# A change to a kernel

A Trainium2 kernel in Tile. Each change is traced through the code before it is run; then its result is given, and at the end why.

## The inputs

From the reference program:

~~~python
D_MODEL = 1024
BATCH = 1
SEQ = 256
DEPTH = 1
DEC_BATCH = 8
DEC_SEQ = 8
PAST_LEN = 2048
PAGE_SIZE = 128
N_META = 16
C_CONV = D_MODEL
CONF_W = 31
D_INNER = 2 * D_MODEL
M_HEADDIM = 64
M_HEADS = D_INNER // M_HEADDIM
M_GROUPS = 8
HPG = M_HEADS // M_GROUPS
M_STATE = 128
M_CONV_W = 4
CONV_DIM = D_INNER + 2 * M_GROUPS * M_STATE
SSD_CHUNK = 128
N_IN = 2 * C_CONV + D_INNER + CONV_DIM + M_HEADS + 2 * D_MODEL
PEER_HEADS = 8
N_KEYS = 128
N_EXPERTS = N_KEYS * N_KEYS
PEER_TOPK = 16
D_KEY = 256
PEER_BLOCK = 256
EPS = 1e-6
kernel_name = "hybrid_conformer_ssd_peer_step"
~~~

The reference program's inputs, by name, type and shape:

~~~text
x_prompt: float32 [1, 256, 1024]
x_sample: float32 [8, 8, 1024]
cache_conf: float32 [1, 8, 30, 1024]
cache_mconv: float32 [1, 8, 3, 4096]
state_ssm: float32 [1, 8, 32, 64, 128]
meta_tokens: float32 [16, 1024]
norm1_w: float32 [1, 1024]
w_in: float32 [1, 1024, 10272]
b_in: float32 [1, 10272]
conf_dw_w: float32 [1, 31, 1024]
conf_dw_b: float32 [1, 1024]
conf_ln_g: float32 [1, 1024]
conf_ln_b: float32 [1, 1024]
w_conf_out: float32 [1, 1024, 1024]
b_conf_out: float32 [1, 1024]
m_conv_w: float32 [1, 4, 4096]
m_conv_b: float32 [1, 4096]
dt_bias: float32 [1, 32]
A_log: float32 [1, 32]
D_skip: float32 [1, 32]
m_norm_w: float32 [1, 2048]
w_m_out: float32 [1, 2048, 1024]
w_o: float32 [1, 1024, 1024]
norm2_w: float32 [1, 1024]
peer_w_q: float32 [1, 1024, 2048]
peer_keys: float32 [1, 8, 2, 128, 128]
peer_u: float32 [1, 16384, 1024]
peer_v: float32 [1, 16384, 1024]
final_norm_w: float32 [1024]
~~~

## The kernel

This version passes the check below. Parts that the changes do not touch are left out, as marked.

~~~python
from contextlib import ExitStack
import numpy as np
import concourse.bass as bass
import concourse.tile as tile
from concourse import mybir
F32 = mybir.dt.float32
F32R = mybir.dt.float32r
BF = mybir.dt.bfloat16
F16 = mybir.dt.float16
I32 = mybir.dt.int32
U32 = mybir.dt.uint32
AF = mybir.ActivationFunctionType
OP = mybir.AluOpType
AX = mybir.AxisListType
D = 1024
KD = 8
TP = 272
NQ = 8
TS = 8
PJ = 512
T = TP + NQ * TS
# ... lines 22 to 28 left out
TILES = ((256, 80), (0, 128), (128, 128))
OTILES = ((256, 64), (0, 128), (128, 128))
PH = 8
NK = 128
# ... lines 33 to 35 left out
NGAT = 128
NX = 8
XQ = 128 // max(NX, 1)
ND = T2 - NGAT - NX
# ... lines 40 to 42 left out
HG = 4
# ... lines 44 to 48 left out
PW = 2
SB = 84
# ... lines 51 to 53 left out
LM = (0.05, 0.05, 0.1, 0.5, 0.999)
# ... lines 55 to 62 left out
PLACE = (42, 55)
LASTP = 126
XW = 70
# ... lines 66 to 87 left out
NCST = _cst_layout()
NCK = CST["segs"][0]
NCM = CST["tri"][0]
# ... lines 91 to 126 left out
    for t0 in (0, 128):
        m[:, t0:t0 + 128] = np.where(i[:, None] <= i[None, :], 0.0, -1e30)
    return m
def body(tc, ia, oa, stop=None):
    nc = tc.nc
    with ExitStack() as top:
        cp = top.enter_context(tc.tile_pool(name="cp", bufs=1))
        ps = top.enter_context(tc.tile_pool(name="ps", bufs=1, space=bass.MemoryType.PSUM))
# ... lines 135 to 137 left out
        xp = xs.enter_context(tc.tile_pool(name="xp", bufs=1, side=RIGHT))
        order = [None]
        pin = [True]
        def mm(*a_, **kw):
            i_ = nc.tensor.matmul(*a_, **kw)
            if pin[0]:
                tc.keep_in_program_order(i_)
        def tr(*a_):
            i_ = nc.tensor.transpose(*a_)
            if pin[0]:
                tc.keep_in_program_order(i_)
        def chain(i_):
            if order[0] is not None:
                tc.add_manual_dep(i_.ins, order[0], mybir.DependencyInfo(mybir.DependencyClass.NoSync,
                                                                         mybir.DependencyReason.DATA),
                                  reason="table order")
            order[0] = i_.ins.name
        chain(nc.scalar.preload_act_table_set("natural_log_exp_and_others"))
        xT = xp.tile([128, KD, T], F32, name="xT")
# ... lines 157 to 164 left out
        def V(name, j):
            o, n = VEC[name]
            return vec[:, o + j:o + j + 1]
# ... lines 168 to 173 left out
        ident = C("ident")
        ones = C("ones")
        def act(out, in_, f, **kw):
            i_ = nc.scalar.activation(out, in_, f, **kw)
            chain(i_)
            return i_
        def pj(name="pj"):
            return ps.tile([128, PJ], F32, name=name, tag="pj", bufs=3)[:, :T]
# ... lines 182 to 195 left out
        def split(h, l, src, on_pool=False, on_dve=False):
            (nc.vector.tensor_copy if on_dve else nc.scalar.copy)(h, src)
            (nc.gpsimd if on_pool else nc.vector).tensor_tensor(l, src, h.bitcast(F32), op=OP.subtract)
        def stack3(dst, src, n, pool, tag):
            w_ = src.shape[-1]
            r_ = pool.tile([128, T], F32, name="s3r", tag=tag, bufs=2)[:n, :w_]
# ... lines 202 to 210 left out
        def proj(out, w, act, first=True, last=True):
# ... lines 212 to 217 left out
            raw = wp.tile([128, KD, 128], F32, name="wraw", bufs=rb[0])
            nc.sync.dma_start(raw, src[i].rearrange("p (k m) -> p k m", m=128))
            h = wp.tile([128, KD, 128], F32R, name="wh", bufs=2)
# ... lines 221 to 226 left out
        lm, nw = [LM[3]], [NW0]
# ... lines 228 to 230 left out
            return ps.tile(shape, F32, name=name, tag="misc", bufs=2)
        wp = top.enter_context(tc.tile_pool(name="wp", bufs=1))
        mix = top.enter_context(ExitStack())
        mp = mix.enter_context(tc.tile_pool(name="mp", bufs=1))
        tp = mix.enter_context(tc.tile_pool(name="tp", bufs=1))
# ... lines 236 to 239 left out
        dp = dt_scope.enter_context(tc.tile_pool(name="dp", bufs=1))
# ... lines 241 to 244 left out
        cstm.append(mp.tile([128, NCM - NCK], F32, name="cstm"))
        cstm.append(dp.tile([128, NCST - NCM], F32, name="cstd"))
# ... lines 247 to 261 left out
        for i in range(3):
            r_ = wp.tile([128, KD, 128], F32, name="wraw", bufs=rb[0])
            nc.sync.dma_start(r_, ia["w_in"][(4, 5, 6)[i]].rearrange("p (k m) -> p k m", m=128))
            raws.append(r_)
            for n_, l_ in (("wh", whs), ("wl", wls)):
                l_.append(wp.tile([128, KD, 128], F32R, name=n_, bufs=2) if i < 2 else
# ... lines 268 to 292 left out
        on, _ = VEC["n1"]
# ... lines 294 to 302 left out
        keep(act(t, t, AF.Exp, scale=-0.5))
# ... lines 304 to 318 left out
        keep(act(e, e, AF.Exp, scale=-1.0))
# ... lines 320 to 333 left out
        ready = [ps.tile([128, PJ], F32, name="pj", tag="pj", bufs=3) for _ in range(3)]
# ... lines 335 to 355 left out
            pf = ps.tile([128, PJ], F32, name=name, tag="pj", bufs=3)
# ... lines 357 to 362 left out
        def spread_in(c0, n, src, rows=128, copy=nc.scalar.copy):
# ... lines 364 to 368 left out
        def step_sizes():
# ... lines 370 to 387 left out
            for i, (t0, L) in enumerate(TILES):
# ... lines 389 to 392 left out
                if i == 0:
                    sg = C("seg")
                    for q in range(9):
                        mm(p3[:, q], sg[:, q:q + 1].to_broadcast([128, 128]), dk[:, H:], start=True, stop=True)
# ... lines 397 to 401 left out
            act(wt_, p2[:, :, 1], AF.Exp)
            act(el, p3, AF.Exp)
# ... lines 404 to 412 left out
            keep(nc.vector.tensor_copy(identb, ident))
            fixed.extend((acs3, id3, mneg, identb))
            yield
        MCAT = MC + TP + NQ * (MC + TS)
        CCAT = CC + TP + NQ * (CC + TS)
        def samp(ap):
            return ap.rearrange("p (q c) -> p q c", q=NQ)
        def conv_long(cat, j, dst):
# ... lines 421 to 425 left out
            for w in range(CW):
                wv = V("conf_w", j * CW + w)
                to = dst if w == CW - 1 else acc
                for lo, hi, i_ in ((0, SQ, cat[:, w + NM:w + TP]), (SQ, T2, cs[:, :, w:w + TS])):
# ... lines 430 to 432 left out
                    if w == 0:
                        nc.scalar.activation(o, i_, AF.Identity, scale=wv, bias=V("conf_b", j))
                    else:
                        t = nc.vector.scalar_tensor_tensor(o, i_, wv, a_, op0=OP.mult, op1=OP.add)
                        if before is not None:
                            tc.declare_no_dep(t.ins, before.ins, reason="prompt and sample columns are disjoint")
                        before = t
            tc.cur_priority = at
        def conv_short(cat, j, dst, of):
            n = MCAT - MC
            o = of[:, :n]
            for w in range(MW):
                wv = V("m_w", j * MW + w)
                if w == 0:
                    nc.scalar.activation(o, cat[:, :n], AF.Identity, scale=wv, bias=V("m_b", j))
                else:
                    nc.vector.scalar_tensor_tensor(o, cat[:, w:w + n], wv, o, op0=OP.mult, op1=OP.add)
# ... lines 450 to 453 left out
        def ccopy(o, i):
            return (nc.scalar.copy if lm[0] != LM[3] else nc.gpsimd.tensor_copy)(o, i)
        def cat_fill(cat, hist, cache):
            nc.gpsimd.memset(cat[:, :hist], 0.0)
            cs = samp(cat[:, hist + TP:])
            i_ = ccopy(cs[:, :, :hist], samp(cache))
            if fills[0]:
                fills[0] -= 1
                keep(i_)
# ... lines 463 to 469 left out
        def xbc(g):
            tiles = [pair(F32, "xg"), None]
            def step(c_, j):
# ... lines 473 to 478 left out
                nc.scalar.activation(cpr[:, NM:], p[:, :SQ], AF.Identity, bias=V("b_in", 8 * g + c_))
                nc.scalar.activation(cpr[:, :NM], p[:, T2:], AF.Identity, bias=V("b_in", 8 * g + c_))
                nc.scalar.activation(csm, samp(p[:, SQ:T2]), AF.Identity, bias=V("b_in", 8 * g + c_))
                cat_save(cat, MC, mnew[:, j, :])
                conv_short(cat, j, tiles[c_ // 2][:, c_ % 2, :], pf[:, :MCAT])
            return tiles, [lambda c_=c_, j=j: step(c_, j) for c_, j in enumerate((2 * g, 2 * g + 1, 16 + g, 24 + g))]
        def zproj(g):
            sz = tp.tile([128, 2, T2], F32, name="sz", bufs=2)
            def step(b):
                p = project(8 * g + 6 + b, xo)[:, :T2]
                act(sz[:, b, :], p, AF.Silu, bias=V("b_in", 8 * g + 6 + b))
            return sz, [lambda b=b: step(b) for b in range(2)]
        def conf(j):
            pa = []
            def value():
                pa.append(project(8 * j + 4)[:, :T])
            def gated():
                pb = project(8 * j + 5)[:, :T]
                sg = tp.tile([128, T], F32, name="xnf", bufs=2)
                act(sg, pb, AF.Sigmoid, bias=V("b_in", 8 * j + 5))
# ... lines 499 to 502 left out
                ba, first = V("b_in", 8 * j + 4), (bool if j else keep)
                first(nc.vector.scalar_tensor_tensor(cpr[:, NM:], pa[0][:, :SQ], ba, sg[:, :SQ], op0=OP.add, op1=OP.mult))
                first(nc.vector.scalar_tensor_tensor(cpr[:, :NM], pa[0][:, T2:], ba, sg[:, T2:], op0=OP.add, op1=OP.mult))
                first(nc.vector.scalar_tensor_tensor(csm, samp(pa[0][:, SQ:T2]), ba, samp(sg[:, SQ:T2]), op0=OP.add, op1=OP.mult))
# ... lines 507 to 510 left out
                if 0 < j < G - 1:
                    nc.gpsimd.tensor_tensor(csum, csum, cb[:, j, :T2], op=OP.add)
# ... lines 513 to 518 left out
        def ssd(g, xg, bc, sz):
            BT, CT = bc[:, 0, :], bc[:, 1, :]
            st = sp.tile([128, NQ, 256], F32, name="st", bufs=2)
            nc.sync.dma_start(st, ia["state"][g])
# ... lines 523 to 526 left out
            def decay(r):
                h = 4 * g + r
                pb = ps.tile([128, T], F32, name="pdec", tag="y", bufs=2)[:, :T2]
                mm(pb, id3[:, h:h + 1].to_broadcast([3 * H, 128]), acs3[:, :T2], start=True, stop=False)
                mm(pb, identb, mneg[:, :T2], start=False, stop=True)
                for i, (t0, L) in enumerate(OTILES):
                    act(dec[:, r, t0:t0 + L], pb[:, t0:t0 + L], AF.Exp, bias=acs[i][:, h:h + 1])
            def growth(b):
                pb = ps.tile([128, T], F32, name="pdec", tag="y", bufs=2)[:, :T2]
                for r in range(2):
                    h = 4 * g + 2 * b + r
                    mm(pb[r * 64:(r + 1) * 64], id3[:, h:h + 1].to_broadcast([3 * H, 64]), acs3[:, :T2],
                       start=True, stop=True)
                act(e2[:, b], pb, AF.Exp)
            def decay_b(q):
                return el[:, q, 4 * g:4 * g + 4, None].to_broadcast([128, 4, P])
            def turn(i):
                p = misc([128, 384], "ptr")
                for c_, src in enumerate((xg[:, 0], xg[:, 1], BT)):
                    tr(p[:, c_ * 128:(c_ + 1) * 128], chunk(src, i, c_), ident)
                x_ = sp.tile([128, 384], F32, name=f"xt{i}")
                nc.scalar.copy(x_[:, 256:], p[:, 256:])
                nc.vector.tensor_tensor(r4(x_[:, :256]), r4(p[:, :256]),
                                        dtok[i][:, 4 * g:4 * g + 4, None].to_broadcast([128, 4, P]), op=OP.mult)
                w_ = sp.tile([128, 4, P], F32, name=f"wx{i}")
                nc.gpsimd.tensor_tensor(w_, r4(x_[:, :256]),
                                        wd[i][:, 4 * g:4 * g + 4, None].to_broadcast([128, 4, P]), op=OP.mult)
                xt.append(x_)
                wx.append(w_.rearrange("p r c -> p (r c)"))
            def inner(i):
                t0, L = OTILES[i]
                p = misc([128, 128], "pcb")
                mm(p[:, :L], chunk(BT, i, 2), CT[:, t0:t0 + L], start=True, stop=True)
                dv = dec[:, :, t0:t0 + L]
                nc.vector.tensor_tensor(dv, dv, p[:, None, :L].to_broadcast([128, 4, L]), op=OP.mult)
            def state(i):
# ... lines 563 to 567 left out
                else:
                    nc.gpsimd.tensor_tensor(r4(h_), r4(hs[-1]), decay_b(8 + i), op=OP.mult)
                    nc.vector.tensor_tensor(h_, h_, p, op=OP.add)
                hs.append(h_)
            def running():
                pq = misc([128, 256], "pq")
                for s_ in range(2):
                    for j in range(4):
                        mm(pq[32 * j:32 * j + 32], cz[:, 4 * s_ + j, :], st[:, 4 * s_ + j, :],
                           start=(s_ == 0), stop=(s_ == 1))
                nc.scalar.copy(oq, pq)
                for q in range(NQ):
                    nc.gpsimd.tensor_tensor(r4(st[:, q]), r4(st[:, q]), decay_b(q), op=OP.mult)
            def out(b):
                py = ps.tile([128, T], F32, name="py", tag="y", bufs=2)[:, :T2]
                po = ps.tile([128, T], F32, name="po", tag="y", bufs=2)[:, :T2]
                bs = slice(b * 128, b * 128 + 128)
                for i, (t0, L) in enumerate(OTILES):
                    for r in (2 * b, 2 * b + 1):
                        s = slice((r % 2) * 64, (r % 2) * 64 + 64)
                        mm(py[s, t0:t0 + L], xt[i][:, r * P:(r + 1) * P], dec[:, r, t0:t0 + L],
                                         start=True, stop=True)
                mm(po[:, SQ:], oq[:, bs], C("selq")[:, :S0], start=True, stop=True)
                for i in (1, 2):
                    t0, L = TILES[i]
                    mm(po[:, t0:t0 + L], hs[i - 1][:, bs], CT[:, t0:t0 + L], start=True, stop=True)
                y = xg[:, b, :T2]
                nc.vector.scalar_tensor_tensor(y, y, V("dskip", 2 * g + b), py, op0=OP.mult, op1=OP.add)
                yo = tp.tile([128, T], F32, name="yo", bufs=2)[:, :T2]
                nc.vector.tensor_tensor(yo, po, e2[:, b], op=OP.mult)
                nc.gpsimd.tensor_tensor(y, y, yo, op=OP.add)
                nc.gpsimd.tensor_tensor(y, y, sz[:, b, :], op=OP.mult)
            def update():
                four = [f() for _ in range(2) for f in (
                    lambda: misc([128, 512], "pst2"), lambda: ps.tile([128, PJ], F32, name="pst2", tag="pj", bufs=3))]
                for r in range(2):
                    for s_ in range(4):
                        t_ = slice(32 * s_, 32 * s_ + 32)
                        mm(four[s_][:, r * 256:(r + 1) * 256], Bm[t_, r], wx[0][t_], start=True, stop=True)
                for s_ in (1, 3, 0, 2):
                    sv = st[:, 2 * s_:2 * s_ + 2].rearrange("p q c -> p (q c)")
                    nc.vector.tensor_tensor(sv, sv, four[s_], op=OP.add)
# ... lines 610 to 622 left out
            for s_ in range(2):
                nc.scalar.copy(cz[:, 4 * s_:4 * s_ + 4, 8 * s_:8 * s_ + 8],
                               CT[:, SQ + 32 * s_:SQ + 32 * s_ + 32].rearrange("p (q t) -> p q t", q=4))
# ... lines 626 to 629 left out
            for r in (2, 0, 1):
                nc.scalar.activation(Bm[:, r], xt[0][:, 256:], AF.Copy, scale=C("segs")[:, r:r + 1])
# ... lines 632 to 647 left out
            nc.gpsimd.tensor_tensor(sq[0], sq[0], sq[1], op=OP.add)
            update()
            nc.sync.dma_start(oa["ssm_s"][g], st)
# ... lines 651 to 655 left out
            else:
                nc.vector.tensor_tensor(pgn, pgn, p[:G], op=OP.add)
            ygf.append(xg)
# ... lines 659 to 665 left out
        def gnorm(g, r24):
            p = ps.tile([128, T], F32, name="pgb", tag="y", bufs=2)[:, :T2]
            mm(p, id3[:, g:g + 1].to_broadcast([3 * H, 128]), r24, start=True, stop=True)
            for b in range(2):
                y = ygf[g][:, b, :T2]
                nc.vector.scalar_tensor_tensor(y, y, V("m_norm", 2 * g + b), p, op0=OP.mult, op1=OP.mult)
        def gsplit(g):
# ... lines 673 to 676 left out
            yg.append((yh, yl))
        def gate_tile(n):
# ... lines 679 to 684 left out
            if n == 10:
                idle.append(tp.tile([128, 2, T2], F32, name="sz", bufs=2))
            return idle[0][:, n - 10] if n < 12 else m2.tile([128, T2], F32, name="gx", bufs=4)
        idle = []
        def gate():
# ... lines 690 to 693 left out
            nc.scalar.activation(s, p, AF.Identity, bias=V("b_in", 64 + j))
            gates.append(s)
        ch = mp.tile([128, KD, T2], F32R, name="ch")
        cl = []
        def conf_out(j):
# ... lines 699 to 703 left out
            nc.vector.scalar_tensor_tensor(ga, p, V("b_co", j), ga, op0=OP.add, op1=OP.mult)
        gates, squares, normed, r24 = [], [], [], []
        def norm_mean():
# ... lines 707 to 711 left out
            for k in range(KD):
                nc.vector.tensor_tensor(cb[:, k, :T2], cb[:, k, :T2], mu, op=OP.subtract)
                sq = tp.tile([128, T2], F32, name="sq", bufs=4)
                nc.scalar.activation(sq, cb[:, k, :T2], AF.Square)
                if k:
                    nc.vector.tensor_tensor(squares[0], squares[0], sq, op=OP.add)
                else:
                    squares.append(sq)
        def norm_scale():
# ... lines 721 to 724 left out
            normed.append(rs)
        def norm_apply(ks):
            for k in ks:
                nc.vector.tensor_tensor(cb[:, k, :T2], cb[:, k, :T2], normed[0], op=OP.mult)
                act(cb[:, k, :T2], cb[:, k, :T2], AF.Silu, scale=V("ln_g", k), bias=V("ln_b", k))
            for k in ks:
                if k in (0, 1):
                    cl.append(tp.tile([128, CCAT], F32R, name="ccat", bufs=2)[:, :T2])
# ... lines 733 to 735 left out
                elif k > 5:
                    cl.append(tp.tile([128, MCAT], F32R, name="mcat", bufs=2)[:, :T2])
# ... lines 738 to 744 left out
        (tiles, steps), (sz, zsteps) = xbc(0), zproj(0)
        for n, f in enumerate(conf(0) + zsteps[:1] + steps + zsteps[1:]):
# ... lines 747 to 751 left out
        sp = ls.enter_context(tc.tile_pool(name="sp", bufs=1))
        cq = [mp.tile([128, T], F32, name="gs", bufs=6)[:, :256].rearrange("p (q c) -> p q c", q=NQ) for _ in range(2)]
        for c_ in cq:
            nc.vector.memset(c_, 0.0)
        oq = mp.tile([128, T], F32, name="gs", bufs=6)[:, :256]
        lm[0] = LM[0]
        old = iter(())
        for g in range(G):
# ... lines 760 to 763 left out
            else:
                lm[0] = LM[1]
# ... lines 766 to 768 left out
            for n, f in enumerate(tasks):
# ... lines 770 to 792 left out
        r24.append(gnorm_stats())
        lm[0] = LM[4]
        for j in range(2, 6):
            conf_out(j)
        lm[0] = LM[1]
# ... lines 798 to 805 left out
        lm[0] = LM[2]
        mh = m2.tile([128, KD, T2], F32R, name="mh")
        ml = m2.tile([128, KD, T2], F32R, name="ml")
        for j in range(KD):
# ... lines 810 to 814 left out
            for s in range(2):
                w = weight(ia["w_mo"], 2 * j + s)
                proj(p, w, lambda k: tuple(yg[4 * s + k // 2][c_][:, k % 2, :] for c_ in range(2)),
                     first=(s == 0), last=(s == 1))
            nc.vector.tensor_tensor(gb, p, gb, op=OP.mult)
            nc.vector.tensor_tensor(ga, ga, gb, op=OP.add)
            split(mh[:, j, :], ml[:, j, :], ga)
        for j in range(KD):
            w = weight(ia["w_o"], j)
            p = pj2()
            proj(p, w, rows(mh, ml))
            x1 = xT[:, j, :T2]
            nc.vector.tensor_tensor(x1, x1, p, op=OP.add)
            nc.scalar.activation(ah[:, j, :T2], x1, AF.Copy, scale=V("n2", j))
            nc.vector.scalar_tensor_tensor(al[:, j, :T2], x1, V("n2", j), ah[:, j, :T2].bitcast(F32),
                                           op0=OP.mult, op1=OP.subtract)
            if j == 0:
                nc.scalar.activation(csum[:, :T2], x1, AF.Square)
            else:
                sq = tp.tile([128, T2], F32, name="sq", bufs=4)
                nc.scalar.activation(sq[:, :T2], x1, AF.Square)
                if j < KD - 1:
                    nc.gpsimd.tensor_tensor(csum[:, :T2], csum[:, :T2], sq[:, :T2], op=OP.add)
        p = ps.tile([128, T], F32, name="pn2", tag="pb", bufs=1)
        nc.tensor.matmul(p[:, :T2], ones, csum[:, :T2], start=True, stop=False)
        nc.tensor.matmul(p[:, :T2], ones, sq[:, :T2], start=False, stop=True)
        o_ = VEC["conf_w"][0]
        rs2 = vec[:, o_:o_ + T2]
        rstd_of(rs2, p[:, :T2], D, tp)
        mix.close()
        nc.sync.dma_start(x1d, xT[:, :, NGAT:NGAT + ND])
        gp = top.enter_context(tc.tile_pool(name="gp", bufs=1))
        nd = gp.tile([128, KD, ND], F32, name="nd")
        ygat = gp.tile([NGAT, D], F32, name="ygat")
        x2m = gp.tile([NGAT, D], F32, name="x2m")
        gid = gp.tile([128, NCOL], I32, name="gid")
        ggw = gp.tile([128, NCOL], F32, name="ggw")
        scg = gp.tile([128, NCOL], F32, name="scg")
        i1T = gp.tile([128, ND], F16, name="i1T")
        i2T = gp.tile([128, ND], F16, name="i2T")
        gT = gp.tile([128, NP, ND], F16, name="gT")
        iorep = gp.tile([128, 128, 4], BF, name="iorep")
        nc.vector.tensor_copy(iorep, C("iota128")[:, :, None].to_broadcast([128, 128, 4]))
        iopw = gp.tile([128, 128, PW], F16, name="iopw")
        nc.vector.tensor_copy(iopw, C("iota128")[:, :, None].to_broadcast([128, 128, PW]))
# ... lines 860 to 866 stand in the diff
        qs = ExitStack()
        qp = qs.enter_context(tc.tile_pool(name="qp", bufs=1))
        def spread(row):
            u = gp.tile([128, 2 * D], F32, name="wuv", bufs=UV)[:, :D]
            nc.sync.dma_start(u, bass.AP(tensor=row.tensor, offset=row.offset, ap=[[0, 128], [1, D]]))
            return u
        n2r = spread(ia["n2row"])
        for c_ in range(2):
            p = misc([128, 512], "px")
            for k in range(4):
                nc.tensor.transpose(p[:NGAT, k * 128:(k + 1) * 128], xT[:, 4 * c_ + k, :NGAT], ident)
            nc.scalar.copy(ygat[:, c_ * 512:(c_ + 1) * 512], p[:NGAT])
        rsT = kp.tile([128, 4], F32, name="rsT")
# ... lines 880 to 890 stand in the diff
            xe = qp.tile([128, 128], F32, name="xe", bufs=2)
            nc.gpsimd.tensor_copy(xe.rearrange("p (q t) -> p q t", t=NX),
                                  rs2[:, None, E0:T2].to_broadcast([128, XQ, NX]))
            p = misc([128, 4], "prs")
            nc.tensor.matmul(p[:, 3:4], xe, ident[:, 0:1], start=True, stop=True)
            nc.scalar.copy(rsT[:, 3:4], p[:, 3:4])
            for c_ in range(2):
                p = misc([128, 512], "px")
                cs = slice(c_ * 512, c_ * 512 + 512)
                for k in range(4):
                    xe = qp.tile([128, 128], F32, name="xe", bufs=2)
                    nc.gpsimd.tensor_copy(xe.rearrange("p (q t) -> p q t", t=NX),
                                          xT[:, 4 * c_ + k, None, E0:T2].to_broadcast([128, XQ, NX]))
                    nc.tensor.transpose(p[:, k * 128:(k + 1) * 128], xe, ident)
                nc.scalar.copy(acce[:NX, cs], p[:NX])
                nc.vector.scalar_tensor_tensor(x2e[:, cs], p, rsT[:, 3:4], n2r[:, cs], op0=OP.mult, op1=OP.mult)
        keys = qp.tile([128, 16, NK], F32, name="keys")
        nc.sync.dma_start(keys, ia["keys"])
        def top16(vals, idx, v, h, late=False):
            L = v.shape[0]
            i_ = nc.vector.max(vals[:L, h, 0:8], v)
            if late:
                tc.add_manual_dep(i_.ins, early[0], mybir.DependencyInfo(mybir.DependencyClass.NoSync,
                                                                         mybir.DependencyReason.DATA),
                                  reason="gathered tokens first")
            nc.vector.max_index(idx[:L, h, 0:8], vals[:L, h, 0:8], v)
# ... lines 917 to 925 stand in the diff
            c = kp.tile([128, PH * 136], F32, name="cand", bufs=1)[:L]
            cf = c[:, :H_ * 136].rearrange("p (h n) -> p h n", h=H_)
            nc.vector.tensor_tensor(cf[:, :, :16], s2[:, :, 0, 0:1].to_broadcast([L, H_, 16]), s2[:, :, 1, :],
                                    op=OP.add)
            nc.vector.tensor_tensor(cf[:, :, 16:].rearrange("p h (a b) -> p h a b", b=8),
                                    s2[:, :, 0, 1:, None].to_broadcast([L, H_, 15, 8]),
                                    s2[:, :, 1, None, :8].to_broadcast([L, H_, 15, 8]), op=OP.add)
            return c, cf
        def table(L, H_, idx):
            sf = kp.tile([128, PH, 2, 16, 4], BF, name="sf", bufs=2)[:L, :H_]
            nc.vector.tensor_copy(sf.rearrange("p h c k t -> p (h c k) t"),
                                  idx.rearrange("p h k -> p (h k)")[:, :, None].to_broadcast([L, H_ * 32, 4]))
            return sf
        def places(L, H_, f):
            lo = kp.tile([128, PH * 16], U32, name="plo")[:L, :H_ * 16]
            rr = kp.tile([128, PH * 16], U32, name="prr")[:L, :H_ * 16]
            ab = [kp.tile([128, PH * 16], BF, name=f"pab{c_}")[:L, :H_ * 16] for c_ in range(2)]
            nc.vector.tensor_scalar(lo, f, 7, None, op0=OP.bitwise_and)
            nc.vector.tensor_scalar(rr, f, 3, None, op0=OP.logical_shift_right)
            nc.vector.tensor_scalar(ab[0], rr, 1.0, 0.0, op0=OP.subtract, op1=OP.max)
            nc.vector.tensor_scalar(ab[1], rr, 1.0, 8.0, op0=OP.is_equal, op1=OP.mult)
            nc.vector.tensor_tensor(ab[1], ab[1], lo, op=OP.add)
            return ab
        def look(out, L, H_, at, sf, half, c):
            e = c.bitcast(BF)[:, :H_ * 256].rearrange("p (g a t) -> p g a t", a=16, t=4)
            nc.vector.tensor_tensor(e, at.rearrange("p (g t) -> p g t", t=4)[:, :, None, :].to_broadcast(
                [L, H_ * 4, 16, 4]), iorep[:L, None, :16].to_broadcast([L, H_ * 4, 16, 4]), op=OP.is_equal)
            m = e.rearrange("p (h q) a t -> p h q (a t)", h=H_)
            nc.vector.tensor_tensor(m, m, sf[:, :, half].rearrange("p h k t -> p h (k t)")[:, :, None].to_broadcast(
                [L, H_, 4, 64]), op=OP.mult)
            for w in (8, 4, 2):
                nc.vector.tensor_tensor(e[:, :, :w], e[:, :, :w], e[:, :, w:2 * w], op=OP.add)
            nc.vector.tensor_tensor(out.rearrange("p (g t) -> p g t", t=4), e[:, :, 0], e[:, :, 1], op=OP.add)
        early = []
        def heads(h0):
            hs_ = slice(h0, h0 + HG)
            cs = slice(16 * h0, 16 * (h0 + HG))
            sf = table(128, HG, si[0][:, 2 * h0:2 * h0 + 2 * HG])
            c, cf = candidates(128, HG, sv[0].rearrange("p (h c) k -> p h c k", c=2)[:, hs_])
            for h in range(HG):
                top16(cv0, ci0, cf[:, h], h0 + h)
            ab = places(128, HG, ci0.rearrange("p h k -> p (h k)")[:, cs])
            pk = kp.tile([128, 2, HG * 16], F32, name="pkh")
            for half in range(2):
                look(pk[:, half], 128, HG, ab[half], sf, half, c)
            idf = kp.tile([128, HG * 16], F32, name="idh")
            nc.vector.scalar_tensor_tensor(idf, pk[:, 0], float(NK), pk[:, 1], op0=OP.mult, op1=OP.add)
            early.append(nc.vector.tensor_copy(gid[:, cs], idf).ins.name)
            g_ = kp.tile([128, HG, 16], F32, name="gh")
            nc.vector.tensor_tensor(g_, cv0[:, hs_], cv0[:, hs_, 0:1].to_broadcast([128, HG, 16]), op=OP.subtract)
            act(g_, g_, AF.Exp, scale=rsT[:, 0:1])
            sm = kp.tile([128, HG], F32, name="smh")
            nc.vector.tensor_reduce(sm, g_, axis=AX.X, op=OP.add)
            nc.vector.reciprocal(sm, sm)
            nc.vector.tensor_tensor(ggw[:, cs].rearrange("p (h k) -> p h k", k=16), g_,
                                    sm[:, :, None].to_broadcast([128, HG, 16]), op=OP.mult)
        COLS = list(range(XAT)) + list(range(NPICK, NCOL)) + list(range(XAT, NPICK))
        pend = {}
        ustep, vstep = [], []
        def gather(c):
            u = gp.tile([128, 2 * D], F32, name="wuv", bufs=UV)
            i_ = nc.gpsimd.indirect_dma_start(out=u, out_offset=None, in_=ia["peer_uv"],
                                              in_offset=bass.IndirectOffsetOnAxis(ap=gid[:, c:c + 1], axis=0))
            steps = ustep + vstep
            if len(steps) > LEAD:
                tc.add_manual_dep(i_.ins, steps[-1 - LEAD], mybir.DependencyInfo(mybir.DependencyClass.Sync,
                                                                          mybir.DependencyReason.DATA),
                                  reason="rows after blocks")
            return u
        def ahead(n):
            for i_ in range(n, min(n + (DEEP if len(vstep) <= HB else NEAR), NCOL)):
                if i_ not in pend:
                    pend[i_] = gather(COLS[i_])
# ... lines 999 to 1004 stand in the diff
            proj(p[:, :T2], w, rows(ah[:, :, :T2], al[:, :, :T2]))
            qT = qTs[j % 3]
# ... lines 1007 to 1017 stand in the diff
                heads(j // 2 - HG + 1)
            if j == 2 * HG - 1:
                ahead(0)
        qs.close()
        xs.close()
        s0p = top.enter_context(tc.tile_pool(name="s0p", bufs=1, side=RIGHT))
        Sm = [s0p.tile([128, SB, ND], F32, name="S0")]
        def Sv(b):
            return Sm[b // SB][:, b % SB, :]
# ... lines 1027 to 1085 stand in the diff
            nc.vector.tensor_copy(ggw[:, NPICK:], back[:, 1])
        def pick_dot(n):
            ahead(n)
            c, u = COLS[n], pend[n]
# ... lines 1090 to 1096 stand in the diff
            a_ = ygat if c < NPICK else acce
            nc.vector.scalar_tensor_tensor(a_, u[:, D:], scg[:, c:c + 1], a_, op0=OP.mult, op1=OP.add)
        def group_sum():
            for c_ in range(2):
                p = misc([128, 512], "pgo")
                cs = slice(c_ * 512, c_ * 512 + 512)
                nc.tensor.matmul(p[:NX], C(f"sel{NX}"), acce[:, cs], start=True, stop=True)
                nc.scalar.copy(x2e[:NX, cs], p[:NX])
        def pick_row(n):
            if NX and n == XAT - 9:
                extra_columns()
            if n < NCOL:
                pick_dot(n)
            if n:
                pick_sum(n - 1)
            if NX and n == XAT + NCOL - NPICK + GLAG:
                group_sum()
        ops = [(2.6, lambda n=n: pick_row(n)) for n in range(NCOL + 1)]
        def take(n):
            t = ops[:n]
            del ops[:n]
            return t
        def mixin(a_, b_):
            out, na, nb = [], len(a_), len(b_)
            for q, t in enumerate(a_):
                out.append(t)
                out += b_[q * nb // na:(q + 1) * nb // na]
            return out
        t1, t2 = topk_tasks(1), topk_tasks(2)
        bg = mixin(t1[:-1] + t2[:-5] + t1[-1:] + t2[-5:-1], take(NU[0] - 4)) + take(4) + t2[-1:]
        class Feed:
            def __init__(self, tasks, steps):
                self.tasks, self.rate, self.credit = list(tasks), sum(c for c, _ in tasks) / steps, 0.0
            def step(self):
                self.credit += self.rate
                while self.tasks and self.credit > 0:
                    c, f = self.tasks.pop(0)
                    self.credit -= c
                    f()
# ... lines 1136 to 1144 left out
        def block(src, i):
            raw = ring()
            nc.sync.dma_start(raw, src[i])
            return raw.rearrange("p (k m) -> p k m", k=KD)
        def u_block(b):
            raw = block(ia["uT"], b)
            tag, nb = (("pj", 3), ("y", 2), ("pj", 3), ("y", 2), ("pj", 3), ("pb", 1))[b % 6]
            p = ps.tile([128, PJ], F32, name="pj", tag=tag, bufs=nb)[:, :T]
            for k in range(KD):
                i_ = nc.tensor.matmul(p[:, :ND], raw[:, k, :], nd[:, k, :], start=(k == 0), stop=(k == KD - 1))
            ustep.append(i_.ins.name)
            nc.scalar.activation(Sv(b), p[:, :ND], AF.Gelu)
        def after(i_, name):
            tc.add_manual_dep(i_.ins, name, mybir.DependencyInfo(mybir.DependencyClass.NoSync,
                                                                 mybir.DependencyReason.DATA), reason="paced")
        def g_step(half, t):
            c0, n = half * HB, HB
            oh = s1p.tile([128, GT * ((NP + 1) * 64 + 128)], F16, name="oh", bufs=OH)
            A = oh[:, :(NP + 1) * n * GT].rearrange("p (q u i t) -> p q u i t", q=NP + 1, u=GT // PW, t=PW)
            B = oh[:, (NP + 1) * n * GT:((NP + 1) * n + 128) * GT].rearrange("p (u i t) -> p u i t", u=GT // PW, t=PW)
            def tb(v, m):
                return v[:, t:t + GT].rearrange("p (u t) -> p u t", t=PW)[:, :, None, :].to_broadcast(
                    [128, GT // PW, m, PW])
            def io(i0, m):
                return iopw[:, None, i0:i0 + m].to_broadcast([128, GT // PW, m, PW])
# ... lines 1170 to 1174 left out
            for q in range(GT):
                for c_ in range(NP):
                    i_ = nc.tensor.matmul(pg[:, q, :], B[:, q // PW, :, q % PW], A[:, c_, q // PW, :, q % PW],
                                          start=(c_ == 0), stop=(c_ == NP - 1))
                    if q == c_ == 0:
                        steps, at = (vstep, 1) if half else (ustep, HB + 1)
                        after(i_, steps[min(len(steps) - 1, at + t * (HB - 4) // ND)])
            for S_, s0, i0, i1 in (((Sm[0], 0, 0, n),) if half == 0 else ((Sm[0], HB, 0, SB - HB), (Sm[1], 0, SB - HB, n))):
# ... lines 1183 to 1185 left out
        def g_tasks(half):
            return [(2.8, lambda t=t: g_step(half, t)) for t in range(0, ND, GT)]
# ... lines 1188 to 1193 left out
        s1p = top.enter_context(tc.tile_pool(name="s1p", bufs=1))
        Sm.append(s1p.tile([128, 128 - SB, ND], F32, name="S1"))
# ... lines 1196 to 1200 left out
        va = [ps.tile([128, PJ], F32, name=f"va{a}", tag=tg, bufs=nb)[:, :2 * ND].rearrange("p (a t) -> p a t", a=2)
              for a, (tg, nb) in enumerate((("y", 2), ("y", 2), ("pb", 1), ("pj", 3)))]
        xr = []
        for k0, n in ((0, 5), (5, 3)):
            r_ = ring()[:, :n * ND].rearrange("p (k t) -> p k t", t=ND)
            nc.sync.dma_start(r_, x1d[:, k0:k0 + n])
            xr += [r_[:, k] for k in range(n)]
        for k in (0, 1, 4, 5, 6, 7, 2, 3):
            nc.tensor.matmul(va[k // 2][:, k % 2], ident, xr[k], start=(k % 2 == 0), stop=False, skip_group_check=True)
        fin = []
        def finish(tiles, load):
            n = len(tiles)
            rs = gp.tile([128, 4, n], F32, name="frs", bufs=2)
            o = [wp.tile([128, D], F32, name="wraw", bufs=rb[0]) for _ in tiles]
            for a, (src, t0, _) in enumerate(tiles):
                nc.scalar.activation(o[a][:, :512], src[0], AF.Square, accum_out=rs[:, 0, a:a + 1])
                nc.vector.tensor_copy(o[a][:, 512:], src[1])
                nc.vector.scalar_tensor_tensor(o[a][:, 512:], o[a][:, 512:], 1.0, src[1], op0=OP.mult, op1=OP.mult,
                                               accum_out=rs[:, 1, a:a + 1])
            nc.vector.tensor_tensor(rs[:, 2], rs[:, 0], rs[:, 1], op=OP.add)
            if load:
                tc.keep_in_program_order(nc.scalar.preload_act_table_set("natural_log_exp_and_others"))
            rstd_of(rs[:, 3], rs[:, 2], D, gp, load=False)
            for a, (src, t0, L) in enumerate(tiles):
                r_, f_ = rs[:, 3, a:a + 1], fin[0]
                for c_ in range(2):
                    cs = slice(c_ * 512, c_ * 512 + 512)
                    if a == 0 and c_ == 0:
                        nc.scalar.activation(o[a][:, cs], src[c_], AF.Copy, scale=r_)
                        nc.gpsimd.tensor_tensor(o[a][:, cs], o[a][:, cs], f_[:, cs], op=OP.mult)
                    else:
                        nc.vector.scalar_tensor_tensor(o[a][:, cs], src[c_], r_, f_[:, cs], op0=OP.mult, op1=OP.mult)
                    (nc.sync if c_ else nc.scalar).dma_start(oa["y"][t0:t0 + L, cs], o[a][:L, cs])
        def v_block(b):
            raw = block(ia["vE"], b)
            for k in range(KD):
                i_ = nc.tensor.matmul(va[k // 2][:, k % 2], raw[:, k, :], Sv(b), start=False, stop=(b == 127),
                                      skip_group_check=True)
                if k == 0:
                    vstep.append(i_.ins.name)
                    if b > LASTP:
                        tc.keep_in_program_order(i_)
        def finish_dense():
            yd = gp.tile([128, KD, ND], F32, name="nd")
            sqd = gp.tile([128, KD, ND], F32, name="sqd", tag="wuv", bufs=UV)
            pr = pj("prd")
            for k in range(KD):
                tc.keep_in_program_order(nc.scalar.activation(sqd[:, k], va[k // 2][:, k % 2], AF.Square))
                nc.tensor.matmul(pr[:, :ND], ones, sqd[:, k], start=(k == 0), stop=(k == KD - 1))
                tc.keep_in_program_order(
                    nc.vector.tensor_scalar(yd[:, k], va[k // 2][:, k % 2], fn[:, k:k + 1], None, op0=OP.mult))
            rs = gp.tile([128, ND], F32, name="rsd")
            rstd_of(rs, pr[:, :ND], D, gp, load=False)
            for k in range(0, KD, 2):
                eng, q = ((nc.vector, nc.sync), (nc.vector, nc.scalar))[k // 2 % 2]
                eng.tensor_tensor(yd[:, k:k + 2], yd[:, k:k + 2], rs[:, None, :].to_broadcast([128, 2, ND]), op=OP.mult)
# ... lines 1257 to 1263 left out
        for b in range(HB, 128):
            v_block(b)
            feed.step()
            if b == LASTP:
                feed.drain()
                fin.append(spread(ia["fnorm"]))
                finish([((y_[:, :512], y_[:, 512:]), t0, L) for y_, t0, L in
                        ((ygat, 0, NGAT),) + (((x2e, NGAT, NX),) if NX else ())], True)
        finish_dense()
def layout(i):
# ... lines 1274 to 1304 left out
    put("n2", feat(f["norm2_w"][0]))
# ... lines 1306 to 1308 left out
    return dict(
        xT=x.T.reshape(8, 128, T).transpose(1, 0, 2),
# ... lines 1311 to 1320 left out
        keys=f["peer_keys"][0].reshape(16, 128, 128).transpose(2, 0, 1),
# ... lines 1322 to 1331 left out
OUT_SHAPES = dict(y=(NGAT + NX, D), yd=(128, KD, ND), conf=(8, 128, 270), mconv=(128, 32, 27), ssm_p=(G, 128, 256), ssm_s=(G, 128, NQ, 256))
def unlayout(r):
    y = np.concatenate([r["y"][:NGAT], r["yd"].transpose(2, 1, 0).reshape(ND, D), r["y"][NGAT:]], 0)
# ... lines 1335 to 1341 left out
def kernel(**inputs):
# ... lines 1343 to 1347 left out
    ia = {k: nc.dram_tensor(f"in_{k}_dram", v.shape, mybir.dt.from_np(v.dtype), kind="ExternalInput").ap()
# ... lines 1349 to 1354 left out
~~~

## The check

Each version is built for the chip and then run in the instruction-level simulator with its race detector on. The run must end, and the outputs must be finite and agree with the reference within bounds. A version can fail by a data race, a semaphore race, a deadlock, NaN or inf, wrong values, a read of memory that it has not written, or a refusal by the build. The simulator fills memory that was never written with NaN and refuses most reads of bytes that still belong to an earlier tile. Tile gives a tile its slot at its first write; tiles of one tag take their slots in the order in which the code first writes them, while other ready work may be reordered; a deadlock over slots is found when the kernel is built.

## Change 1, to the kernel above

~~~diff
--- before.py
+++ after.py
@@ -860,7 +860,7 @@
         if NX:
             x2e = gp.tile([128, D], F32, name="x2e")
             acce = gp.tile([128, D], F32, name="acce")
-            xig = gp.tile([64, 2, NK], F32, name="xig")
+            xig = gp.tile([128, 2, NK // 2], F32, name="xig")
             xigd = dr.tile([XQ, NX, 2, NCOL - NPICK], F32, name="xigd")
         ks = ExitStack()
         kp = ks.enter_context(tc.tile_pool(name="kp2", bufs=1))
@@ -880,11 +880,18 @@
         p = misc([128, 4], "prs")
         for i, (t0, L) in enumerate(KTILES):
             nc.tensor.matmul(p[:L, i:i + 1], rs2[:, t0:t0 + L], ident[:, 0:1], start=True, stop=True)
+            if i == 2:
+                nc.tensor.matmul(p[64:, i:i + 1], rs2[:, t0:t0 + L], ident[:, 0:1], start=True, stop=True)
+                L = 128
             nc.scalar.copy(rsT[:L, i:i + 1], p[:L, i:i + 1])
-        nc.vector.scalar_tensor_tensor(x2m, ygat, rsT[:, 0:1], n2r, op0=OP.mult, op1=OP.mult)
-        for k in range(KD):
-            nc.vector.scalar_tensor_tensor(nd[:, k, :], xT[:, k, NGAT:NGAT + ND], V("n2", k), rs2[:, NGAT:NGAT + ND],
-                                           op0=OP.mult, op1=OP.mult)
+        def expert_inputs():
+            nc.scalar.activation(x2m, ygat, AF.Copy, scale=rsT[:, 0:1])
+            nc.gpsimd.tensor_tensor(x2m, x2m, n2r, op=OP.mult)
+            for k in range(KD):
+                nc.scalar.activation(nd[:, k], xT[:, k, NGAT:NGAT + ND], AF.Copy, scale=V("n2", k))
+                if k % 2:
+                    nk = nd[:, k - 1:k + 1]
+                    nc.gpsimd.tensor_tensor(nk, nk, rs2[:, None, NGAT:NGAT + ND].to_broadcast([128, 2, ND]), op=OP.mult)
         def extra_tokens():
             E0 = NGAT + ND
             nc.gpsimd.memset(acce, 0.0)
@@ -917,9 +924,10 @@
             nc.vector.match_replace(v, vals[:L, h, 0:8], v, -3.0e38)
             nc.vector.max(vals[:L, h, 8:16], v)
             nc.vector.max_index(idx[:L, h, 8:16], vals[:L, h, 8:16], v)
-        sv = [kp.tile([128, 16, 16], F32, name=f"sv{i}") for i in range(3)]
-        si = [kp.tile([128, 16, 16], U32, name=f"si{i}") for i in range(3)]
-        sall = kp.tile([128, 2, 16, NK], F32, name="sall")
+        heads_of = (PH, PH, PH // 2)
+        sv = [kp.tile([128, 2 * n, 16], F32, name=f"sv{i}") for i, n in enumerate(heads_of)]
+        si = [kp.tile([128, 2 * n, 16], U32, name=f"si{i}") for i, n in enumerate(heads_of)]
+        sall = [None] + [kp.tile([128, 2 * n, NK], F32, name="sall") for n in heads_of[1:]]
         cv0 = kp.tile([128, PH, 16], F32, name="cv0")
         ci0 = kp.tile([128, PH, 16], U32, name="ci0")
         def candidates(L, H_, s2):
@@ -999,6 +1007,7 @@
         qTs = [qp.tile([128, 384], F32, name=f"qT{i}") for i in range(3)]
         for t in qTs:
             nc.gpsimd.memset(t[:, T2:], 0.0)
+        lm[0] = 0.0
         for j in range(16):
             w = weight(ia["w_q"], j)
             p = pj()
@@ -1007,11 +1016,14 @@
             nc.scalar.copy(qT[:, :T2], p[:, :T2])
             p = misc([128, 3, NK], "psc")
             for i, (t0, L) in enumerate(KTILES):
-                nc.tensor.matmul(p[:, i], qT[:, t0:t0 + 128], keys[:, j, :], start=True, stop=True)
-                s_ = sall[:, i - 1, j] if i else kp.tile([128, NK], F32, name="sco", bufs=9)
-                nc.scalar.copy(s_[:L], p[:L, i])
+                n, up = 2 * heads_of[i], 64 * (j // (2 * heads_of[i]))
+                nc.tensor.matmul(p[:, i], qT[:, t0 - up:t0 - up + 128], keys[:, j, :], start=True, stop=True)
+                s_ = sall[i][:, j % n] if i else kp.tile([128, NK], F32, name="sco", bufs=9)
+                scored = nc.scalar.copy(s_[up:up + L], p[up:up + L, i]).ins.name
                 if i == 0:
                     top16(sv[i], si[i], s_[:L], j)
+            if j == 4:
+                expert_inputs()
             if j == EXTRA:
                 extra_tokens()
             if j % (2 * HG) == 2 * HG - 1:
@@ -1027,59 +1039,65 @@
         bg = []
         def topk_tasks(i):
             t0, L = KTILES[i]
+            nh, Lt, L = heads_of[i], L, 128
             cv = kp.tile([128, PH, 16], F32, name="cv", bufs=2)
             ci = kp.tile([128, PH, 16], U32, name="ci", bufs=2)
             out = []
             st = {}
-            for j in range(16):
-                out.append((1.3, lambda j=j: top16(sv[i], si[i], sall[:L, i - 1, j], j, late=j > 5)))
+            for j in range(2 * nh):
+                out.append((1.3, lambda j=j: top16(sv[i], si[i], sall[i][:, j], j, late=i == 2 or j > 5)))
             def cand():
-                st["sf"] = table(L, PH, si[i][:L])
-                st["c"], st["cand"] = candidates(L, PH, sv[i][:L].rearrange("p (h c) k -> p h c k", c=2))
+                st["sf"] = table(L, nh, si[i])
+                st["c"], st["cand"] = candidates(L, nh, sv[i].rearrange("p (h c) k -> p h c k", c=2))
             out.append((2.4, cand))
-            for h in range(PH):
+            for h in range(nh):
                 out.append((1.3, lambda h=h: top16(cv, ci, st["cand"][:, h], h)))
             def pick(half):
                 if half == 0:
-                    st["ab"] = places(L, PH, ci[:L].rearrange("p h k -> p (h k)"))
-                st[half] = kp.tile([128, PH * 16], F32, name=f"pick{half}", bufs=2)
-                look(st[half][:L], L, PH, st["ab"][half], st["sf"], half, st["c"])
+                    st["ab"] = places(L, nh, ci[:, :nh].rearrange("p h k -> p (h k)"))
+                st[half] = kp.tile([128, PH * 16], F32, name=f"pick{half}", bufs=2)[:, :nh * 16]
+                look(st[half], L, nh, st["ab"][half], st["sf"], half, st["c"])
             out.append((5.0, lambda: pick(0)))
             out.append((4.0, lambda: pick(1)))
             def soft():
-                g_ = kp.tile([128, PH, 16], F32, name="gsm", bufs=2)
-                nc.vector.tensor_tensor(g_[:L], cv[:L], cv[:L, :, 0:1].to_broadcast([L, PH, 16]), op=OP.subtract)
-                nc.scalar.activation(g_[:L], g_[:L], AF.Exp, scale=rsT[:L, i:i + 1])
-                sm = kp.tile([128, PH], F32, name="sm", bufs=2)
-                nc.vector.tensor_reduce(sm[:L], g_[:L], axis=AX.X, op=OP.add)
-                nc.vector.reciprocal(sm[:L], sm[:L])
-                nc.vector.tensor_tensor(g_[:L], g_[:L], sm[:L, :, None].to_broadcast([L, PH, 16]), op=OP.mult)
+                g_ = kp.tile([128, PH, 16], F32, name="gsm", bufs=2)[:, :nh]
+                nc.vector.tensor_tensor(g_, cv[:, :nh], cv[:, :nh, 0:1].to_broadcast([L, nh, 16]), op=OP.subtract)
+                nc.scalar.activation(g_, g_, AF.Exp, scale=rsT[:, i:i + 1])
+                sm = kp.tile([128, PH], F32, name="sm", bufs=2)[:, :nh]
+                nc.vector.tensor_reduce(sm, g_, axis=AX.X, op=OP.add)
+                nc.vector.reciprocal(sm, sm)
+                nc.vector.tensor_tensor(g_, g_, sm[:, :, None].to_broadcast([L, nh, 16]), op=OP.mult)
                 st["g"] = g_.rearrange("p a b -> p (a b)")
             out.append((1.0, soft))
             def place():
-                n_ = min(L, NGAT + ND - t0)
+                n_ = min(Lt, NGAT + ND - t0)
                 p = misc([128, 3, 128], "pix")
                 for c_, v in enumerate((st[0], st[1], st["g"])):
-                    i_ = nc.tensor.transpose(p[:, c_, :L], v[:L], ident[:L, :L])
-                    tc.add_manual_dep(i_.ins, ustep[PLACE[i - 1]], mybir.DependencyInfo(mybir.DependencyClass.NoSync,
-                                                                              mybir.DependencyReason.DATA),
-                                      reason="behind the block")
+                    for r_ in ((slice(0, 128),) if i == 1 else (slice(0, 64), slice(64, 128))):
+                        if i == 1:
+                            i_ = nc.tensor.transpose(p[:, c_], v, ident)
+                        else:
+                            i_ = nc.tensor.matmul(p[r_, c_, :64], v[r_], ident[r_, r_], start=True, stop=True)
+                        tc.add_manual_dep(i_.ins, ustep[PLACE[i - 1]], mybir.DependencyInfo(
+                            mybir.DependencyClass.NoSync, mybir.DependencyReason.DATA), reason="behind the block")
                 cs = slice(t0 - NGAT, t0 - NGAT + n_)
                 nc.vector.tensor_copy(i1T[:, cs], p[:, 0, :n_])
                 nc.vector.tensor_copy(i2T[:, cs], p[:, 1, :n_])
                 nc.vector.tensor_scalar(gT[:, 0, cs], p[:, 2, :n_], GS, None, op0=OP.mult)
                 nc.vector.scalar_tensor_tensor(gT[:, 1, cs], p[:, 2, :n_], GS, gT[:, 0, cs], op0=OP.mult,
                                                op1=OP.subtract)
-                if n_ < L:
-                    nc.vector.scalar_tensor_tensor(xig[:L, 0], st[0][:L], float(NK), st[1][:L], op0=OP.mult, op1=OP.add)
-                    nc.vector.tensor_copy(xig[:L, 1], st["g"][:L])
+                if n_ < Lt:
+                    nc.vector.scalar_tensor_tensor(xig[:, 0], st[0], float(NK), st[1], op0=OP.mult, op1=OP.add)
+                    nc.vector.tensor_copy(xig[:, 1], st["g"])
             out.append((2.5, place))
             return out
         def extra_columns():
             m = NCOL - NPICK
-            src = xig[ND - 128:ND - 128 + NX].rearrange("t c (q m) -> t c q m", m=m)
-            for c_ in range(2):
-                after(nc.sync.dma_start(xigd[:, :, c_].rearrange("q t m -> t q m"), src[:, c_]), ustep[XW])
+            for up in (0, 64):
+                src = xig[up + ND - 128:up + ND - 128 + NX].rearrange("t c (q m) -> t c q m", m=m)
+                for c_ in range(2):
+                    after(nc.sync.dma_start(xigd[up // m:(up + 64) // m, :, c_].rearrange("q t m -> t q m"), src[:, c_]),
+                          ustep[XW])
             back = gp.tile([128, 2, m], F32, name="xback")
             after(nc.sync.dma_start(back, xigd.rearrange("q t c m -> (q t) c m")), ustep[XR])
             nc.vector.tensor_copy(gid[:, NPICK:], back[:, 0])
@@ -1090,7 +1108,9 @@
             w = scg[:, c:c + 1]
             nc.vector.scalar_tensor_tensor(u[:, :D], u[:, :D], 1.0, x2m if c < NPICK else x2e,
                                            op0=OP.mult, op1=OP.mult, accum_out=w)
-            nc.scalar.activation(w, w, AF.Gelu)
+            i_ = nc.scalar.activation(w, w, AF.Gelu)
+            tc.add_manual_dep(i_.ins, scored, mybir.DependencyInfo(mybir.DependencyClass.NoSync,
+                                                                   mybir.DependencyReason.DATA), reason="scores first")
             nc.scalar.activation(w, w, AF.Copy, scale=ggw[:, c:c + 1])
         def pick_sum(n):
             c, u = COLS[n], pend.pop(n)
~~~

### Trace

1. The diff, hunk by hunk.
 - `xig` goes from [64, 2, 128] to [128, 2, 64] in `gp`.
 - `rsT` column 2 gets a second matmul into `p[64:, 2:3]` and a 128-row copy. `x2m` and `nd` move into `expert_inputs()` on ScalarE and GpSimd.
 - `sv` and `si` get `2 * n` rows for `heads_of = (8, 8, 4)`. `sall` changes from one `kp` tile [128, 2, 16, NK] to a list of two `kp` tiles.
 - `lm[0] = 0.0` is set before the query loop.
 - The score loop uses `up` and `n`, writes `sall[i][:, j % n]`, records `scored`, and calls `expert_inputs()` at `j == 4`.
 - `topk_tasks` runs with 128 partitions and `nh` heads. `place()` uses two 64-row matmuls when `i == 2`. `extra_columns` issues four stores.
 - `pick_dot` gains a NoSync dependency on `scored`.

2. Sizes. T = 272 + 64 = 336. `oa["y"]` has NGAT + NX = 136 rows. `KTILES` is left out, but the old `xig[:L]` with 64 rows, the `qT` width of 384 and `rsT[:, 3:4]` for the extras fit (0,128), (128,128), (256,64) with T2 = 320. ND is then 320 - 128 - 8 = 184. XQ = 16, and m = NCOL - NPICK must be 8 for 16 * 8 = 128 picks per extra token.

3. `rsT`. For i = 2 the first matmul writes `p[:64, 2:3]` and the second writes `p[64:, 2:3]` from the same 64 columns of `rs2`. Is any row of the 128-row copy unwritten? Rows 0..63 and 64..127 are both covered. The two start=True clears touch different quadrants (the Trainium skill's PSUM page puts the zero region at bank × written quadrants), and earlier columns are finished values whose data is not cleared. This closes.

4. `expert_inputs`. `x2m` is `ygat` scaled per partition, then multiplied by `n2r`, all in SBUF, so GpSimd may do it. `nd` pairs are written at odd k: k = 1 covers 0:2, k = 7 covers 6:8. `ygat` is filled by `nc.scalar.copy(ygat[...], p[:NGAT])` earlier. The first use of `x2m` is `pick_dot`, and that of `nd` is `u_block`, both traced after the query loop, whereas the call is at j = 4. `qs.close()` comes later too, and `n2r` lives in `gp`. Could its rotating `wuv` slot be retaken by a gather? The earliest call, `ahead(0)`, is traced at j = 7, after this read, so the tile release covers it. This closes.

5. Score indices. j = 0: for i = 2, n = 8, up = 0, columns 256:384 of `qT`; rows 0..63 are tokens 256..319. j = 7: row 7, up = 0. j = 8: up = 64, columns 192:320, so output rows 64..127 are tokens 256..319, stored at `sall[2][64:128, 0]`. j = 15: row 7 upper half. For i = 0 and 1, n = 16 and `j // 16` = 0, so up = 0. Columns past T2 come from the memset. Every byte of [128, 8, 128] is written by j = 15, and starts at 64 are quadrant starts. The indices close.

6. Slots of `sall`. The line is `sall = [None] + [kp.tile([128, 2 * n, NK], F32, name="sall") for n in heads_of[1:]]`. There is neither `tag` nor `bufs`, and `kp` is `tile_pool(name="kp2", bufs=1)`. Does the name act as the tag? The code gives `name="wraw", bufs=rb[0]`, `name="xe", bufs=2` and `name="sco", bufs=9` with no tag, and a buffer count means something only when the name groups them. `sv{i}`, `si{i}`, `qT{i}` and `pab{c_}`, tiles that must live together, carry distinct names. `yd = gp.tile(..., name="nd")` reuses the dead `nd` the same way. So both `sall` tiles share one slot of 16 * 128 * 4 = 8192 bytes. The former code had one tile under this name, hence no conflict.

7. Do the lifetimes of the two tiles overlap? Trip j = 0 writes, in code order, `sall[1][:, 0]` (i = 1, takes the slot) and then `sall[2][:, 0]` (i = 2, asks for a slot). The latter can be placed only once `sall[1]` is released, after all of its accessors: the copies of j = 1..15 and the sixteen `top16(sv[1], si[1], sall[1][:, j], ...)` of `topk_tasks(1)`, which run in the background after the query loop.

8. Can the scheduler move those later copies ahead of the blocked one? Each score copy reads `p = misc([128, 3, NK], "psc")`, and `misc` has `tag="misc", bufs=2`. The j = 0 tile `p` is read by the blocked copy for i = 2, so it is never released. The same holds for j = 1. The j = 2 `psc` then has no slot, so its matmuls cannot be issued, and the copy to `sall[1][:, 2]` cannot happen. That copy is needed for the release of `sall[1]`. The cycle is: `sall[2]` first write → release of `sall[1]` → copy of j = 2 → third `misc` slot → release of j = 0's `psc` → `sall[2]` first write. No reordering opens it, as both tags hand out slots in code order. This follows through to a deadlock over slots, found at build.

9. Remaining places. `place()`, i = 2: `matmul(p[r_, c_, :64], v[r_], ident[r_, r_])` gives picks 0..63 on rows 0..63 and picks 64..127 on rows 64..127, with K = 64; v is 64 wide after the `[:, :nh * 16]` slice. The two halves use different row tiles and share a bank. The Trainium skill's PSUM page records the collision between row tiles for one bank × quadrant, while the quoted guide warns per bank; here the quadrants differ (0-1 against 2-3). That stays a small risk, reached only later. `n_` = 56 and `tensor_copy(i1T[:, cs], p[:, 0, :56])` reads written columns.

10. `extra_columns`: `xig[56:64]` and `xig[120:128]`, each 64 wide, become q = 8 by m = 8, stored at `xigd[0:8]` and `xigd[8:16]`. Together they fill all 16 rows of q before `back` reads them. The DRAM shape matches. This closes.

11. `top16` with `late=i == 2 or j > 5` names `early[0]`, filled by `heads(0)` at j = 7, before the tasks run. `scored` ends as the last copy, j = 15, i = 2. `pick_dot` is traced after it, so that edge points backward and adds no cycle of its own. `soft()` reads `rsT[:, 2:3]` on 128 rows, written per step 3. The code in `weight` that uses `lm` is left out.

12. Weighing. The index changes hold together, and the row-tile pair in `place()` is only a possible fault, met late. The shared one-buffer slot of the two `sall` tiles is certain on every schedule and met first: the build should report a slot deadlock near the first trips of the query loop. The remaining doubt is whether the name is the tag, which the `bufs` arguments without tags support strongly.

Verdict before the run: it deadlocks (chance of passing: 4 in 100).

### Result

The version deadlocked.

~~~text
DeadlockException: Deadlock detected!
Tile sall_6675 (needed by I-6728, InstTensorCopy from kernel.py::1022) is waiting for a slot of tag 'sall' (without tag= or offset=, a tile's tag is its name) of pool 'kp2' (bufs=1); all of that tag's slots are held by sall_6674.
Tile xe_7231 (needed by I-7232, InstTensorCopy from kernel.py::909) is waiting for a slot of tag 'xe' (without tag= or offset=, a tile's tag is its name) of pool 'qp' (bufs=2); all of that tag's slots are held by xe_7222, xe_7228.
Tile psc_6806 (needed by I-6807, InstMatmult from kernel.py::1020) is waiting for a slot of tag 'misc' of pool 'ps' (bufs=2); all of that tag's slots are held by psc_6716, psc_6761.
Tile pj_7137 (needed by I-7138, InstMatmult from kernel.py::142) is waiting for a slot of tag 'pj' (without tag= or offset=, a tile's tag is its name) of pool 'ps' (bufs=3); all of that tag's slots are held by pj_6929, pj_6974, pj_7019.
Tile wh_7259 (needed by I-7261, InstTensorCopy from kernel.py::197) is waiting for a slot of tag 'wh' (without tag= or offset=, a tile's tag is its name) of pool 'wp' (bufs=2); all of that tag's slots are held by wh_7133, wh_7178.
Tile wraw_7437 (needed by I-7438, InstDMACopy from kernel.py::219) is waiting for a slot of tag 'wraw' (without tag= or offset=, a tile's tag is its name) of pool 'wp' (bufs=4); all of that tag's slots are held by wraw_7257, wraw_7302, wraw_7347, wraw_7392.
If the tiles on a line above must be live at the same time, raise bufs= for their tag or give some of them another tag.
  line 1371, in kernel: with tile.TileContext(nc, schedule_with_timeline_sim=True) as tc:
~~~

## Trying a fix

Steps 6 to 8 found it. `sall_6675`, the copy target at line 1022, waits for `sall_6674` in `kp2` (bufs=1), and `psc_6806` waits behind `psc_6716` and `psc_6761`. The repair must give each `sall` tile its own tag, as `sv` and `si` have.

~~~diff
--- before.py
+++ after.py
@@ -928,5 +928,5 @@
         sv = [kp.tile([128, 2 * n, 16], F32, name=f"sv{i}") for i, n in enumerate(heads_of)]
         si = [kp.tile([128, 2 * n, 16], U32, name=f"si{i}") for i, n in enumerate(heads_of)]
-        sall = [None] + [kp.tile([128, 2 * n, NK], F32, name="sall") for n in heads_of[1:]]
+        sall = [None] + [kp.tile([128, 2 * n, NK], F32, name=f"sall{i}") for i, n in enumerate(heads_of[1:], 1)]
         cv0 = kp.tile([128, PH, 16], F32, name="cv0")
         ci0 = kp.tile([128, PH, 16], U32, name="ci0")
~~~

`sall1` and `sall2` each get a slot, so the first copy for `i == 2` waits for no release and the `psc` slots turn over again. They take 8192 + 4096 = 12288 bytes per partition, under the 16384 of the former single tile, so space should suffice. The risk left is a fault that the build never reached: the two row tiles in `place()`, or the pacing edges with fewer background tasks. Passing is likely. Chance of passing: 87 in 100.

The patched version passed the check.

The run confirms that two tags end the deadlock and that the unchanged `place()` and pacing pass too, though no run tested those alone; the patched version was not run on a chip. The patch cures the fault, adds no order and gives up nothing of the change. The first cause says "must give each `sall` tile its own tag", but `bufs=2` supplies a second slot as well, as the message offers, for 16384 bytes.

## Why change 1 failed

The rule that decides is Tile's, stated in the message: without `tag=` or `offset=`, a tile's tag is its name. Tiles of one tag share its `bufs` slots, and a slot changes hands after the last use of the tile in it. Before the change, one `sall` tile held the scores for i = 1 and i = 2, so the tag had no second claimant.

On a chip. The build stops while the instructions are being ordered, so no program exists and nothing reaches a chip.

The trace in hindsight. The forecast before the run was right. Step 6 decided it by placing both `sall` tiles on one slot, and steps 7 and 8 built the cycle through `misc`; these three hold.

The result settles the doubt left in step 12, whether the name is the tag. Steps 2, 3, 5 and 9 rest on the left-out `KTILES`, and steps 2 and 10 inferred m = 8 from a left-out `NCOL - NPICK`. The pair of 64-row matmuls in `place()`, named in step 9 as a small risk, stands unchanged in the patched version, and the check accepted it there.

To carry over. When one tile is split into several, whether by a comprehension, a loop or separate calls, check that the tiles alive at the same time have their own names or tags, or that `bufs` covers those that share one. If neither holds, follow what the blocked first write holds up, such as the release of a tile it reads, to see whether the slot can still be released.
